# A change to a kernel

A Trainium2 kernel in Tile. Each change is traced through the code before it is run; then its result is given, and at the end why.

## The inputs

From the reference program:

~~~python
D_MODEL = 1024
BATCH = 1
SEQ = 512
DEPTH = 2
CHUNK = 64
N_MIXERS = 2
N_MAMBA = (DEPTH + 1) // 2
N_RWKV = DEPTH // 2
N_VRES = max(N_RWKV - 1, 0)
D_FF = 2816
FFN_HALF = 0.5
NORM_EPS = 1e-6
N_NORMS = 6
M_EXPAND = 2
M_D_INNER = M_EXPAND * D_MODEL
M_HEADDIM = 64
M_HEADS = M_D_INNER // M_HEADDIM
M_GROUPS = 8
M_HPG = M_HEADS // M_GROUPS
M_D_STATE = 128
M_D_CONV = 4
M_CONV_DIM = M_D_INNER + 2 * M_GROUPS * M_D_STATE
M_D_IN_PROJ = M_D_INNER + M_CONV_DIM + M_HEADS
M_DT_MIN = 0.001
M_DT_MAX = 0.1
M_NORM_EPS = 1e-5
R_HEAD = 64
R_HEADS = D_MODEL // R_HEAD
R_DECAY_LORA = 64
R_AAA_LORA = 64
R_MV_LORA = 32
R_GATE_LORA = 128
R_N_SHIFT = 6
R_LNX_EPS = 64e-5
R_L2_EPS = 1e-12
kernel_name = "hybrid_mamba2_rwkv7_macaron_sandwich"
_first_inputs = setup_inputs
_narrow_inputs = setup_inputs
~~~

The reference program's inputs, by name, type and shape:

~~~text
x: float32 [1, 512, 1024]
norms: float32 [2, 6, 1024]
ffn_w_in: float32 [2, 2, 1024, 5632]
ffn_w_out: float32 [2, 2, 2816, 1024]
m_in_proj: float32 [1, 1024, 6176]
m_conv_w: float32 [1, 4, 4096]
m_conv_b: float32 [1, 4096]
m_dt_bias: float32 [1, 32]
m_A_log: float32 [1, 32]
m_D: float32 [1, 32]
m_norm_w: float32 [1, 2048]
m_out_proj: float32 [1, 2048, 1024]
r_mix: float32 [1, 6, 1024]
r_w_rkv: float32 [1, 3, 1024, 1024]
r_w_o: float32 [1, 1024, 1024]
r_w0: float32 [1, 1024]
r_w1: float32 [1, 1024, 64]
r_w2: float32 [1, 64, 1024]
r_a0: float32 [1, 1024]
r_a1: float32 [1, 1024, 64]
r_a2: float32 [1, 64, 1024]
r_v0: float32 [0, 1024]
r_v1: float32 [0, 1024, 32]
r_v2: float32 [0, 32, 1024]
r_g1: float32 [1, 1024, 128]
r_g2: float32 [1, 128, 1024]
r_k_k: float32 [1, 1024]
r_k_a: float32 [1, 1024]
r_r_k: float32 [1, 16, 64]
r_lnx_w: float32 [1, 1024]
r_lnx_b: float32 [1, 1024]
~~~

## The kernel

This version passes the check below. Parts that the changes do not touch are left out, as marked.

~~~python
from contextlib import ExitStack
from itertools import chain
import numpy as np
import concourse.bass as bass
import concourse.bacc as bacc
import concourse.tile as tile
from concourse import mybir
from concourse.bass_utils import run_bass_kernel_spmd
F32 = mybir.dt.float32
F32R = mybir.dt.float32r
I32 = mybir.dt.int32
AF = mybir.ActivationFunctionType
ALU = mybir.AluOpType
ORDERED = {mybir.EngineType.Activation, mybir.EngineType.DVE, mybir.EngineType.Pool}
PSUM = bass.MemoryType.PSUM
DRAM = bass.MemoryType.DRAM
P = 128
T = 512
HT = 256
HALF = (slice(0, 256), slice(256, 512))
SLAB = 1024
D = 1024
KD = D // P
DFF = 2816
KF = DFF // P
EPS = 1e-6
# ... lines 27 to 49 left out
NP = 8
SQ = 8
S0 = "ttxxx"
S1 = "xxt"
SEQ = "s00ezN1x11NN10x110nxN00n0111222tt22NNx02x"
FIRST = "KlGlVltioHHtGGKziiGzK"
UNIT = "aagagahakkgaahtgkazvtaaoza"
UNIT_F = "afkkaghakgafgfhfafgfaavoafzttaaza"
DECAY = float(np.exp(-0.5))
REPS = 64e-5
def step(g, n=1):
# ... lines 61 to 68 stand in the diff
        self.pos = 0
        self.lo_eng = nc.vector
# ... lines 71 to 77 stand in the diff
    def _raw(self, i):
        ap = self.aps[i]
        n = ap.shape[-1]
# ... lines 81 to 107 stand in the diff
            made = i, self._parts(i, *t, self.nc.vector)
            yield
        self._send(*made)
        yield
    def _send(self, i, parts):
        for z, d in zip(parts, self.kept[i]):
            self.nc.sync.dma_start(d, z.bitcast(F32))
    def pause_after(self, n):
# ... lines 116 to 128 stand in the diff
        i = self.pos
        self.pos += 1
        self.prefetch(i)
        return self.parts[i]
class Stage:
    TAIL = 4
    def __init__(self, t, gi, scale):
# ... lines 136 to 152 stand in the diff
    def early(self, hf):
        return iter(())
# ... lines 155 to 164 stand in the diff
        for hf in range(2):
            for k in range(KD):
                self.pre_x(hf, k)
            self.ready(hf)
            for _ in self.head(hf):
                pass
    def add(self, hf, k, z):
        h = self.t.h[k][:, HALF[hf]]
        self.t.tt(h, h, z, ALU.add, self.nc.gpsimd if k % 2 else self.nc.vector)
    def body(self, nxt):
        raise NotImplementedError
class Trunk:
    def __init__(self, ctx, tc, ins, out, plan=("ffn0", "mamba", "ffn1", "ffn2", "rwkv", "ffn3")):
        nc = self.nc = tc.nc
        self.tc, self.ins = tc, ins
        self.const = ctx.enter_context(tc.tile_pool(name="const", bufs=1))
# ... lines 181 to 197 stand in the diff
        self.cst = self.const.tile([P, C_END], F32, tag="cst", name="cst")
        nc.scalar.dma_start(self.vec[:, :V_CW], ins["vec"][:, :V_CW])
        for hf in range(2):
            self.stream.load_ahead(hf + 1)
            for k in range(KD):
                nc.sync.dma_start(self.h[k][:, HALF[hf]], x[:, k, HALF[hf]])
        self.stream.load_ahead(4)
        nc.sync.dma_start(self.cst, ins["cst"])
        nc.sync.dma_start(self.vec[:, V_CW:], ins["vec"][:, V_CW:])
        self.ident = self.cst[:, C_ID:C_ID + P]
        self.ones = self.cst[:, C_ONE:C_ONE + P]
        self.tri = self.cst[:, C_TRI:C_TRI + P]
        self.fill = iter(())
        self.new_rs()
        first = stages[0]
        first.start()
        for i, st in enumerate(stages):
            st.body(stages[i + 1] if i + 1 < len(stages) else Output(self, out))
    def slot(self, name, dtype=F32):
        return self.slots.tile([P, T], dtype, tag="s", name=name)
    def bank(self, name):
        return self.ps.tile([P, T], F32, tag="ps", name=name)
    def mm(self, out, lhsT, rhs, start, stop=True):
        self.nc.tensor.matmul(out, lhsT, rhs, start=start, stop=stop, skip_group_check=True)
    def mm3(self, out, w, x, start, stop):
        self.mm(out, w[0], x[0], start, False)
        self.mm(out, w[0], x[1], False, False)
        self.mm(out, w[1], x[0], False, stop)
    def parts(self, t):
        hh, hl = self.slot("hh", F32R), self.slot("hl", F32R)
        self.nc.scalar.copy(hh, t)
        self.nc.vector.tensor_tensor(out=hl, in0=t, in1=hh.bitcast(F32), op=ALU.subtract)
        return hh, hl
    def tt(self, out, a, b, op, eng=None):
        (eng or self.nc.vector).tensor_tensor(out=out, in0=a, in1=b, op=op)
    def stt(self, out, a, s, b, op0, op1):
        self.nc.vector.scalar_tensor_tensor(out=out, in0=a, scalar=s, in1=b, op0=op0, op1=op1)
    def rsqrt(self, y, x):
        for _ in self.rsqrt_steps(y, x):
            step(self.fill)
# ... lines 238 to 244 stand in the diff
        self.tt(t, g, g, ALU.mult)
        self.stt(t, t, -3.562951, x, ALU.mult, ALU.mult)
        self.stt(g, t, 1.50227, g, ALU.add, ALU.mult)
        yield
        self.tt(t, g, g, ALU.mult)
        self.stt(t, t, 64.0 / 9.0, x, ALU.mult, ALU.mult)
        yield
        self.stt(t, t, -10.0 / 3.0, t, ALU.add, ALU.mult)
        self.stt(y, t, 5.0, g, ALU.add, ALU.mult)
        yield
    def new_rs(self):
        self.rs_bank = self.bank("rs_bank")
    def row_sums(self, ssq, nb, acc=None):
        acc = self.rs_bank if acc is None else acc
        for b in range(nb):
# ... lines 260 to 269 stand in the diff
    def row_spread(self, r, nb, rb=None):
        rb = self.rs_bank[:, HT:] if rb is None else rb
        for b in range(nb):
            self.mm(rb[:, b * P:(b + 1) * P], r[:, b:b + 1].broadcast_to([P, P]), self.ident, start=(b == 0))
        return rb
    def squares(self, hf, step, eng=None):
        res = []
        for k in range(KD):
            s2, h = self.slot("sq")[:, :HT], self.h[k][:, HALF[hf]]
            if k % 2 and not eng:
                self.tt(s2, h, h, ALU.mult)
            else:
                self.nc.scalar.square(s2, h)
            if k % step:
                self.tt(res[-1], res[-1], s2, ALU.add, eng or (self.nc.vector if hf else self.nc.gpsimd))
# ... lines 285 to 291 stand in the diff
        deep = tail == 8 < nk
        whole = wide or not (side or deep)
        place, pairs, banks = {}, {}, []
        def by_tile(ms):
            for m in ms:
                b = self.bank(f"acc{m}")
                banks.append(b)
                for hf in range(2):
                    place[hf, m] = b[:, HALF[hf]]
        def by_half(hf, mps):
            for mp in mps:
                b = pairs[hf, mp] = self.bank(f"acc{hf}{mp}")
                for j in range(2):
                    place[hf, 2 * mp + j] = b[:, HALF[j]]
        if whole:
            by_tile(range(2 * len(mps)))
        else:
            for hf in range(1 if side else 2):
                by_half(hf, mps)
        one_half = bool(side) and not wide
        side = side or iter(())
        def cols(m, k):
            c = (k % 2 * 4 + m % 4 if wide else m) * P
            return slice(c, c + P)
        def mm(hf, m, k, w, x):
            c = cols(m, k)
            self.mm3(place[hf, m], [a[:, c] for a in w], [a[:, HALF[hf]] for a in x],
                     k == 0 and (hf, m // 2) in pairs and m % 2 == 0, k == nk - 1)
        def mm_all(m, k, w, x):
            c = cols(m, k)
            self.mm3(banks[m], [a[:, c] for a in w], x, k == 0, k == nk - 1)
        slab = lambda k: self.stream.get() if k % 2 == 0 or not wide else ws[-1]
        ws, xs = [], []
        order = ExitStack()
        if wide:
            order.enter_context(self.tc.manual_schedule(engines=ORDERED))
        for k in range(nk):
            if deep and k == nk - tail:
                self.stream.pause_after(tail)
            if not deep or k < nk - tail:
                ws.append(slab(k))
            xs.append(get(k))
            if k < nk - tail:
                for m in range(2 * len(mps)):
                    if whole:
                        mm_all(m, k, ws[-1], xs[-1])
                    else:
# ... lines 339 to 344 stand in the diff
                    step(side)
        for _ in side:
            pass
        order.close()
        def products(hf, ms):
            for m in ms:
                for k in range(nk - tail, nk):
                    mm(hf, m, k, ws[k], xs[k])
        def across(hf, mps, ks=range(0 if wide else nk - tail, nk)):
            for k in ks:
                if k == len(ws):
                    ws.append(slab(k))
                for mp in mps:
                    for m in (2 * mp, 2 * mp + 1):
                        mm(hf, m, k, ws[k], xs[k])
        tg, sqs = [[], []], [None, None]
        def square(sq, hf, m):
            nc.scalar.square(sq[:, HALF[m % 2]], place[hf, m])
        def squared(hf, mp, sq=None):
            if sq is None:
# ... lines 365 to 371 left out
            if mp:
                self.tt(sq, sqs[hf], sq, ALU.add, eng)
            if mp == 3:
                self.tt(sq[:, HALF[0]], sq[:, HALF[0]], sq[:, HALF[1]], ALU.add)
# ... lines 376 to 379 left out
        def scale_tile(hf, m):
            if m % 2 == 0:
                tg[hf].append(self.slot("tg"))
            g = self.vec[:, gi * 8 + m:gi * 8 + m + 1]
            nc.vector.tensor_scalar(out=tg[hf][m // 2][:, HALF[m % 2]], in0=place[hf, m], scalar1=g, scalar2=None,
                                    op0=ALU.mult)
        def evac(hf, mp):
            squared(hf, mp)
            scaled(hf, mp)
# ... lines 389 to 395 stand in the diff
                v = tg[hf][mp].rearrange("p (j t) -> p j t", j=2)
                self.tt(v, v, rb.unsqueeze(1).broadcast_to([P, 2, HT]), ALU.mult)
            times(0)
            if last:
                times(1)
            yield
            for mp in range(4):
                for k in (2 * mp, 2 * mp + 1):
                    nxt.add(hf, k, tg[hf][mp][:, HALF[k % 2]])
                if mp < 3 - last:
                    times(mp + 1 + last)
                for k in (2 * mp, 2 * mp + 1):
                    nxt.pre_x(hf, k)
                yield
            yield from nxt.early(hf)
        def run(ops):
            for i in ops:
# ... lines 413 to 416 left out
                elif i in "012":
                    nxt.pair(int(i))
                elif i in "st":
                    self.stream.lo_eng = nc.vector if i == "s" else nc.gpsimd
                    self.stream.parts_ahead(len(self.stream.parts) - self.stream.pos + 1)
                    self.stream.lo_eng = nc.vector
                else:
                    if i == "N":
                        self.fill = xa
                    step({"x": xa, "y": xb, "q": pb}.get(i, nb))
                    self.fill = iter(())
        with self.tc.manual_schedule(engines=ORDERED):
            if wide:
# ... lines 430 to 435 left out
                self.stream.pause_after(nk // 2)
# ... lines 437 to 441 left out
                for i in range(4):
                    across(1, (2,), range(i * nk // 4, (i + 1) * nk // 4))
# ... lines 444 to 447 left out
                self.stream.parts_ahead(4)
                evac(1, 3)
            else:
                if one_half:
                    by_half(1, mps)
                for mp in range(4):
                    if deep and mp % 2 == 0:
                        across(0, (mp, mp + 1))
                    elif tail < min(nk, 8):
# ... lines 457 to 473 left out
                for mp in range(4):
                    if deep:
                        for i in range(2):
                            ks = nk - tail + 4 * i
# ... lines 478 to 483 left out
                        if mp == 2:
                            self.stream.resume()
                            self.stream.hold = True
                            xa, xb, pb, nb = nxt.mixing(0), nxt.mixing(1), nxt.products(), norm(1)
# ... lines 488 to 492 left out
            self.stream.hold = True
            if deep:
                with self.tc.manual_schedule(engines=ORDERED | {mybir.EngineType.PE}):
                    run(SEQ)
                    for i in range((nxt.HEAD + nxt.MORE) // 2):
                        while nxt.done[i] < KD:
                            nxt.pair(i)
                    for _ in chain(xa, nb, xb, pb):
                        pass
            else:
                ha, nb = nxt.head(0), norm(1)
                step(na)
                nxt.ready(0)
                step(ha, 2)
                step(nb)
                step(ha, 2)
                step(nb)
                for _ in range(5):
                    step(ha)
                    step(nb)
                rows = next(iter(nxt.rows), iter(()))
                step(rows)
                self.stream.prefetch(self.stream.pos)
                nxt.ready(1)
                hb = nxt.head(1)
                step(hb, 5)
                step(rows)
                for _ in hb:
                    pass
            if not deep:
                self.stream.hold = False
                self.stream.prefetch()
    def proj(self, outs, x, t0, n, m=P, step=P, first=True, side=None):
        for k in range(KD):
            for o, w, c in outs:
                self.mm3(o, [a[:, c + k * step: c + k * step + m] for a in w], [a[:, t0:t0 + n] for a in x[k]],
                         first and k == 0, k == KD - 1)
            if side and k in (3, 7):
                next(side, None)
class Output(Stage):
    def __init__(self, t, out):
        self.t, self.nc, self.rows = t, t.nc, []
        self.o = out.rearrange("p (k t) -> p k t", k=KD)
    def add(self, hf, k, z):
        self.t.tt(z, z, self.t.h[k][:, HALF[hf]], ALU.add, self.nc.gpsimd if k % 2 else self.nc.vector)
        (self.nc.scalar if hf and k % 2 == 0 else self.nc.sync).dma_start(self.o[:, k, HALF[hf]], z)
    def pre_x(self, hf, k):
        pass
    def ready(self, hf):
        pass
    def head(self, hf):
# ... lines 544 to 552 stand in the diff
            self.hw = [t.stream.get() for _ in range(2 * self.HEAD)]
            self.hb, self.hid = [], {}
        banks = [t.bank("head") for _ in range(self.HEAD)]
        self.hb.append(banks)
        for k in range(KD):
            for j in range(self.HEAD):
                for i in range(2):
                    ms = slice(k * P, (k + 1) * P)
                    t.mm3(banks[j][:, HALF[i]], [a[:, ms] for a in self.hw[2 * j + i]],
                          [a[:, HALF[hf]] for a in self.x[k]], k == 0 and i == 0, k == KD - 1)
            yield
    def start(self):
        t = self.t
        t.stream.hold = True
        self.hb, self.hid, self.hw = [[t.bank("head") for _ in range(self.HEAD)] for _ in HALF], {}, []
        def tile(hf, m):
            for k in range(KD):
                t.mm3(self.hb[hf][m // 2][:, HALF[m % 2]], [a[:, k * P:(k + 1) * P] for a in self.hw[m]],
                      [a[:, HALF[hf]] for a in self.x[k]], k == 0 and m % 2 == 0, k == KD - 1)
        for hf in range(2):
            for k in range(KD):
                self.pre_x(hf, k)
                if hf == 0 and k in (1, 7):
                    self.hw.append(t.stream.get())
            for m in range(2):
                tile(hf, m)
        for m in range(2, 2 * self.HEAD):
            self.hw.append(t.stream.get())
            for hf in range(2):
                tile(hf, m)
        self.ready(0)
        self.ready(1)
        t.stream.hold = False
# ... lines 586 to 600 stand in the diff
                self.gate(j, HALF[hf], HT, [b[:, HALF[0]], b[:, HALF[1]]])
        def between():
            step(self.rows[1])
            yield
            gates(0)
            yield
            yield
            step(self.rows[1])
            gates(1)
# ... lines 610 to 630 stand in the diff
        return [ins["mdt"]] + [ins["min"][j] for j in range(48)] + [ins["mout"][j] for j in range(16)]
    def head(self, hf):
        t = self.t
        if hf == 0:
            self.hw = [t.stream.get() for _ in range(4)]
            self.dtb, self.xb, self.hb = t.bank("dt"), t.bank("x0"), []
        b = t.bank("head")
        self.hb.append(b)
        for k in range(KD):
            x = [a[:, HALF[hf]] for a in self.x[k]]
            t.mm3(self.dtb[:MH, HALF[hf]], [a[:, k * MH:(k + 1) * MH] for a in self.hw[0]], x,
                  k == 0 and hf == 0, k == KD - 1)
            for i in range(2):
                t.mm3(b[:, HALF[i]], [a[:, k * P:(k + 1) * P] for a in self.hw[1 + i]], x,
                      k == 0 and i == 0, k == KD - 1)
            t.mm3(self.xb[:, HALF[hf]], [a[:, k * P:(k + 1) * P] for a in self.hw[3]], x,
                  k == 0 and hf == 0, k == KD - 1)
            yield
    def softplus(self, out, x, n):
        t, nc = self.t, self.nc
        sm = lambda nm: t.small.tile([P, P], F32, tag="sp_" + nm, name=nm, bufs=1)[:, :n]
        e, s, q, p = sm("e"), sm("s"), sm("q"), sm("p")
        t.stt(e, x, -1.0, x, ALU.mult, ALU.max)
        nc.scalar.activation(e, e, AF.Exp, scale=-1.0)
        nc.vector.tensor_scalar(out=s, in0=e, scalar1=2.0, scalar2=None, op0=ALU.add)
# ... lines 656 to 659 left out
        for d in (15, 13, 11, 9, 7, 5, 3):
            t.stt(p, p, 1.0 / d, q, ALU.add, ALU.mult)
        t.stt(p, p, 1.0, s, ALU.add, ALU.mult)
        nc.vector.tensor_scalar(out=e, in0=x, scalar1=0.0, scalar2=None, op0=ALU.max)
        t.stt(out, p, 2.0, e, ALU.mult, ALU.add)
    def body(self, nxt):
        t, nc = self.t, self.nc
        vec, rs = t.vec, self.rs
        sm = lambda nm: t.small.tile([P, P], F32, tag="m_" + nm, name=nm, bufs=1)
        rows_d = t.dram.tile([2, MH, T], F32, tag="mrows", name="mrows")
        yn_d = t.dram.tile([2 * MG, P, T], F32, tag="myn", name="myn")
# ... lines 671 to 673 left out
        def conv(raws):
            a = [t.slot("conv") for _ in raws]
            w = lambda ti, j: vec[:, V_CW + ti * 4 + j: V_CW + ti * 4 + j + 1]
            for z, (raw, ti) in zip(a, raws):
                nc.scalar.activation(z, raw, AF.Identity, scale=w(ti, 3), bias=vec[:, V_CB + ti: V_CB + ti + 1])
            yield
            for z, (raw, ti) in zip(a, raws):
                for s in (1, 2, 3):
                    t.stt(z[:, s:], raw[:, :T - s], w(ti, 3 - s), z[:, s:], ALU.mult, ALU.add)
            yield
            for z in a:
                nc.scalar.activation(z, z, AF.Silu)
            yield a
        def scaled(bank):
            r = t.slot("raw")
            t.tt(r, bank, rs, ALU.mult)
            return r
        def start():
            yield
            step(self.rows[1])
            yield
            nc.scalar.activation(ea[:, :MH], vec[:, V_AL:V_AL + MH], AF.Exp)
            step(self.rows[1])
            dtr = t.slot("dtr")[:MH]
            t.tt(dtr, self.dtb[:MH], rs[:MH], ALU.mult)
            nc.vector.tensor_scalar(out=dtr, in0=dtr, scalar1=vec[:MH, V_DT:V_DT + 1], scalar2=None, op0=ALU.add)
            raw0 = [t.slot("raw") for _ in range(2)]
            for i in range(2):
                for hf in range(2):
                    t.tt(raw0[i][:, HALF[hf]], self.hb[hf][:, HALF[i]], rs[:, HALF[hf]], ALU.mult)
# ... lines 704 to 711 left out
            t.stt(c4(da), c4(dt), -1.0, ea[:, :MH].unsqueeze(1).broadcast_to([P, 4, MH]), ALU.mult, ALU.mult)
# ... lines 713 to 727 left out
            t.tt(ee, pa[:, P:2 * P], acum, ALU.subtract)
            nc.scalar.activation(ee, ee, AF.Exp)
            nc.scalar.activation(eend, pa[:, P:2 * P], AF.Exp)
            load(0)
# ... lines 732 to 736 left out
            xf = next(xc)
            for z in zs:
                nc.scalar.activation(z, z, AF.Silu)
            yield bcf + xf + zs
        rows, erows = {}, {}
        def load(g):
            rows[g], erows[g] = [], []
            for h in range(4 * g, 4 * g + 4):
                for i, lst in ((0, rows), (1, erows)):
                    lst[g].append(t.slot("row"))
                    nc.sync.dma_start(lst[g][-1], rows_d[i, h:h + 1, :].broadcast_to([P, T]))
        def ssd(g, Bf, Cf, x0, x1, z0, z1):
            heads = range(4 * g, 4 * g + 4)
            hs = slice(4 * g, 4 * g + 4)
            rw, er = rows.pop(g), erows.pop(g)
# ... lines 752 to 755 left out
            for c in range(4):
                cs = slice(c * P, (c + 1) * P)
                t.mm(pcb[:, cs], Bf[:, cs], Cf[:, cs], c == 0)
            bt, cb = t.slot("bt"), t.slot("cb")
            nc.scalar.copy(bt, pb)
# ... lines 761 to 763 left out
            for cp in range(2):
                px = t.bank("xT")
                for c in range(2):
                    for q, xf in enumerate((x0, x1)):
                        nc.tensor.transpose(px[:, (2 * c + q) * P:(2 * c + q + 1) * P],
                                            xf[:, (2 * cp + c) * P:(2 * cp + c + 1) * P], t.ident)
# ... lines 770 to 776 left out
            for hl, h in enumerate(heads):
                r = rw[hl]
                for c in range(4):
                    nc.vector.tensor_scalar(out=r[:, c * P:(c + 1) * P], in0=r[:, c * P:(c + 1) * P],
                                            scalar1=acum3[:, c, h:h + 1], scalar2=0.0, op0=ALU.subtract, op1=ALU.min)
                nc.scalar.activation(r, r, AF.Exp)
            for r, e in zip(rw, er):
# ... lines 784 to 787 left out
            for c in range(3):
# ... lines 789 to 791 left out
                if c == 0:
                    nc.scalar.copy(s, pst[:, :256])
                else:
                    v = lambda z: z.rearrange("p (h d) -> p h d", h=4)
                    t.tt(v(s), v(st[-1]), eend3[:, c, hs].unsqueeze(2).broadcast_to([P, 4, 64]), ALU.mult)
                    t.tt(s, s, pst[:, :256], ALU.add)
# ... lines 798 to 800 left out
            for q, (xf, zf) in enumerate(((x0, z0), (x1, z1))):
                py = t.bank("y")
                for c in range(4):
                    for part in range(2):
                        if part and not c:
                            continue
# ... lines 807 to 815 left out
                t.stt(y, xf, vec[:, V_D + 2 * g + q: V_D + 2 * g + q + 1], py, ALU.mult, ALU.add)
                t.tt(y, y, zf, ALU.mult, nc.gpsimd)
                s2 = t.slot("sq")
                nc.scalar.square(s2, y)
                ys.append(y)
                sqs.append(s2)
            if g + 1 < MG:
                load(g + 1)
            t.tt(sqs[0], sqs[0], sqs[1], ALU.add, nc.gpsimd)
# ... lines 825 to 827 left out
            r = t.row_rstd(4, 1.0 / 256, MEPS, ga)
            yield
            rb = t.row_spread(r, 4, t.bank("g_rb"))
            for q in range(2):
                nw = vec[:, V_NW + 2 * g + q: V_NW + 2 * g + q + 1]
                t.stt(ys[q], ys[q], nw, rb, ALU.mult, ALU.mult)
                nc.sync.dma_start(yn_d[2 * g + q], ys[q])
            yield
        def project(side=None):
# ... lines 837 to 840 left out
        def ahead(loads, parts):
# ... lines 842 to 847 left out
        order = ExitStack()
        order.enter_context(t.tc.manual_schedule(engines=ORDERED))
        t.stream.lo_eng = nc.gpsimd
        first = start()
        next(first)
        last = project(first)
        o = project(first)
        for _ in range(2):
            first.send(last)
            last, o = o, project()
# ... lines 858 to 885 left out
        def get(k):
            ahead(k + 5, k + 3)
            return yp[k]
# ... lines 889 to 895 left out
class Rwkv(Stage):
    HEAD = 4
    MORE = 2
    TAIL = 8
    def slabs(self):
# ... lines 901 to 908 left out
    def early(self, hf):
# ... lines 910 to 922 left out
    def mix(self, i, sl, xs, head=False):
        t, nc, prev = self.t, self.nc, None
        a, b = max(sl.start, 1), sl.stop
        def split(k, m, x):
# ... lines 927 to 948 left out
    def mixing(self, hf):
        t = self.t
        sl = HALF[hf]
# ... lines 952 to 974 left out
    def keys(self, hf, k, i=None):
        t, sl = self.t, HALF[hf]
# ... lines 977 to 981 left out
    def body(self, nxt):
        t, nc = self.t, self.nc
        vec = t.vec
# ... lines 985 to 1019 left out
        t.stream.split_ahead = 3
        t.stream.pause_after(27 - len(self.pk))
        def col_sums(acc, j, sq, np=NP):
            n = sq.shape[1]
            t.mm(acc[:2 * np, :n], sel[:, 16 * j:16 * j + 2 * np], sq, j == 0, j == np - 1)
        def zeros():
            rs = t.slot("rh", F32R), t.slot("rl", F32R)
# ... lines 1027 to 1052 left out
        def low_weights():
# ... lines 1054 to 1056 left out
            for z in (self.om, vec[:, V_MIX:V_MIX + 48]):
                m = z.rearrange("p (i k) -> p k i", k=KD)[:, :, 1::3]
                parts = []
# ... lines 1060 to 1076 left out
        order = ExitStack()
        order.enter_context(t.tc.manual_schedule(engines=ORDERED))
        t.stream.hold = True
# ... lines 1080 to 1094 left out
        hid = t.slot("lh")
# ... lines 1096 to 1101 left out
        t.stream.hold = False
        t.stream.prefetch()
        step(ka, 3)
        for _ in mx:
# ... lines 1106 to 1134 left out
        def decay(i):
            sg, al, e, _ = st[i]
# ... lines 1137 to 1140 left out
        def operands(i):
            en, al, e, rows = st.pop(i)
            k = ks.pop(i)
            ar = t.stream.split.tile([P, SLAB], F32, tag="whi", name="ars")
            bk = t.stream.split.tile([P, SLAB], F32, tag="wlo", name="bks")
            kr, m = t.slot("kr"), t.slot("m")
            nc.scalar.activation(m, al, AF.Identity, scale=hka[:, i:i + 1], bias=ka1[:, i:i + 1])
            nc.scalar.activation(al, al, AF.Identity, scale=-0.5, bias=half[:, 0:1])
            t.stt(kr, k, nkk[:, i:i + 1], rows, ALU.mult, ALU.mult)
            t.tt(m, m, k, ALU.mult, nc.gpsimd)
            t.tt(far(bk), qs(m), qs(en), ALU.mult, nc.gpsimd)
            a4, k4, e4 = near(ar), qs(kr), qs(e)
            t.tt(a4[:, :, :, 1:], k4[:, :, :, 1:], e4[:, :, :, :63], ALU.mult)
            nc.scalar.copy(a4[:, :, :, 0:1], k4[:, :, :, 0:1])
            b5 = abd[i % 2].rearrange("p (q s h t) -> p q s h t", q=4, s=2, h=2)
            for h in range(2):
                hp = slice(h * 64, h * 64 + 64)
                nc.scalar.copy(b5[hp, :, :, h, :], a4[hp])
            t.tt(al, al, kr, ALU.mult)
            t.tt(near(bk), qs(al), qs(en), ALU.mult)
            nc.scalar.copy(epc[:, i, :], c8(e)[:, :, 63])
            st[i] = ar, bk, e
# ... lines 1163 to 1174 left out
        def keep(i, pm):
            gs = t.slot("gs")
            nc.scalar.copy(gs, pm)
            nc.sync.dma_start(gd[:, :, i, :], gs.rearrange("p (c t) -> p c t", c=4))
        def invert():
            tm = [t.stream.raw.tile([P, 32, 32], F32, tag="raw", name="tm") for _ in range(2)]
# ... lines 1181 to 1191 left out
            for s in range(1, 31):
                n = 31 - s
                for b in range(2):
                    t3 = tp[:, b, :s * n].rearrange("p (r t) -> p r t", r=s)
# ... lines 1196 to 1207 left out
        def buffers(gq):
            z2 = [t.stream.split.tile([P, SLAB], F32, tag=tag, name="arb") if gq else
                  t.stream.raw.tile([P, SLAB], F32, tag="raw", name="arb") for tag in ("whi", "wlo")]
# ... lines 1211 to 1217 left out
        units = {}
        part = lambda z, il: z[il // 2][:, (il % 2) * 256:(il % 2 + 1) * 256]
        def load(cq, gq):
            un = units[cq, gq] = {"ar": [], "bk": []}
            for j in range(2):
                for nm, src in (("ar", ard), ("bk", bkd)):
                    z = t.slot(nm)
                    nc.sync.dma_start(z.rearrange("p (i x) -> p i x", i=2), src[cq, gq, :, 2 * j:2 * j + 2, :])
                    un[nm].append(z)
            for il in range(4):
                for h in range(2):
                    hp = slice(64 * h, 64 * h + 64)
                    nc.sync.dma_start(arb[gq][il][hp].rearrange("p (c h t) -> p c h t", c=2, h=2)[:, :, h, :],
                                      ard[cq, gq, hp, il, :].rearrange("p (c t) -> p c t", c=2))
# ... lines 1232 to 1242 left out
        def prep(cq, gq):
# ... lines 1244 to 1344 left out
        for n in range(2 * NP):
# ... lines 1346 to 1385 left out
            if n >= 2 * NP - 2:
                if n == 2 * NP - 2:
                    side = prep(0, 0)
                steps("ggvhhkkk" if n % 2 else "gg")
        for _ in inv:
            pass
        gh, y_n = [], []
        def gates():
# ... lines 1394 to 1396 left out
            hid = t.slot("lg")
# ... lines 1398 to 1401 left out
        def places():
            for gq in range(2):
                inverses(0, gq)
                yield
            y_n.extend(zeros() for _ in range(2))
            yield
        second = prep(0, 1)
        side = {**side, **{c.upper(): z for c, z in second.items()}, "l": gates(), "i": places()}
        def advance(cq, gq):
# ... lines 1411 to 1415 left out
            for c2 in range(2):
# ... lines 1417 to 1429 left out
                xs = t.slot("xs")
# ... lines 1431 to 1438 left out
                for il in range(4):
                    cs = slice(il * P, (il + 1) * P)
# ... lines 1441 to 1458 left out
        def finish(hf):
            sl = HALF[hf]
            acc = t.bank("vacc")
# ... lines 1462 to 1469 left out
            ms, r = (t.slot(nm)[:2 * NP, :HT] for nm in ("ms", "rr"))
# ... lines 1471 to 1488 left out
        def split(i, sl):
# ... lines 1490 to 1494 left out
        with t.tc.manual_schedule(engines=ORDERED | {mybir.EngineType.PE}):
            steps(FIRST)
            for j in range(NP - 1):
# ... lines 1498 to 1501 left out
                side = prep(*us[j + 1]) if j else second
                steps(UNIT if j < 4 else UNIT_F, a=advance(*us[j]), f=fin)
        t.stream.resume()
        for _ in fin:
# ... lines 1506 to 1509 left out
        def last():
# ... lines 1511 to 1517 left out
def layouts(inputs):
# ... lines 1519 to 1525 left out
    tiles = w[:, :6144].reshape(KD, P, 48, P).transpose(2, 1, 0, 3)
    order = []
# ... lines 1528 to 1545 left out
    sl = lambda v: v.reshape(KD, P, -1).transpose(1, 0, 2).reshape(P, -1)
# ... lines 1547 to 1552 left out
    one = lambda m: m.astype(np.float32)
    strict, incl, same = one(i < j), one(i <= j), np.kron(np.eye(2), np.ones((64, 64))).astype(np.float32)
# ... lines 1555 to 1565 left out
        np.eye(P, dtype=np.float32), np.ones((P, P), np.float32), np.triu(np.ones((P, P), np.float32)),
    ], axis=1)
    return {k: np.ascontiguousarray(v) for k, v in a.items()}
def kernel(**inputs):
    nc = bacc.Bacc("TRN2", target_bir_lowering=False, num_devices=1)
    arrays = layouts(inputs)
    ins = {k: nc.dram_tensor(f"in_{k}_dram", v.shape, mybir.dt.from_np(v.dtype), kind="ExternalInput").ap()
# ... lines 1573 to 1579 left out
~~~

## The check

Each version is built for the chip and then run in the instruction-level simulator with its race detector on. The run must end, and the outputs must be finite and agree with the reference within bounds. A version can fail by a data race, a semaphore race, a deadlock, NaN or inf, wrong values, a read of memory that it has not written, or a refusal by the build. The simulator fills memory that was never written with NaN and refuses most reads of bytes that still belong to an earlier tile. Tile gives a tile its slot at its first write; tiles of one tag take their slots in the order in which the code first writes them, while other ready work may be reordered; a deadlock over slots is found when the kernel is built. The race detector takes semaphore waits and drains, with what follows from them, as order. Queue order serves between TensorE's matmuls and transposes, except in the row-tile case below; on another engine it does not order a compute instruction's write after an earlier compute instruction's read, whatever the distance. It also counts as data races, when nothing orders them, two engines on one PSUM bank and 32-partition quadrant, reads included; two matmuls from different row tiles of one tiling mode into one bank and quadrant; and two Pool instructions in which different Q7 cores both read or both write the same 16 partitions, the cores being counted from each operand's start partition. A wait on an engine's compute instruction covers its earlier compute instructions. Most reads of SBUF or PSUM bytes last written under another tensor's name are refused, padding included.

## Change 1, to the kernel above

~~~diff
--- before.py
+++ after.py
@@ -61,8 +61,8 @@
     for _ in range(n):
         next(g, None)
 class Stream:
-    def __init__(self, nc, raw, split, dram, aps, stored, ahead=6, split_ahead=4):
-        self.nc, self.raw, self.split, self.aps = nc, raw, split, aps
+    def __init__(self, nc, raw, split, dram, aps, stored, own, ahead=6, split_ahead=4):
+        self.nc, self.raw, self.split, self.aps, self.own = nc, raw, split, aps, own
         self.kept = {i: [dram.tile([P, SLAB], F32, tag=f"{z}{i}", name=f"{z}_d") for z in ("khi", "klo")]
                      for i in range(stored[0], stored[0] + stored[1])}
         self.loaded, self.parts = [], []
@@ -71,7 +71,7 @@
         self.ahead, self.split_ahead = ahead, split_ahead
         self.limit = len(aps)
         self.hold = False
-    def _load(self, upto):
+    def load(self, upto):
         while len(self.loaded) < min(upto + 1, self.limit):
             i = len(self.loaded)
             self.loaded.append(None if i in self.kept else self._raw(i))
@@ -81,27 +81,33 @@
         t = self.raw.tile([P, SLAB], F32, tag="raw", name=f"raw{i}")
         self.nc.sync.dma_start(t[:, :n], ap)
         return t, n
-    def _places(self, i):
+    def places(self, i=""):
         return [self.split.tile([P, SLAB], F32R, tag=z, name=f"{z}{i}") for z in ("whi", "wlo")]
     def _parts(self, i, t, n, eng):
-        hi, lo = self._places(i)
+        hi, lo = self.places(i)
         self.nc.scalar.copy(hi[:, :n], t[:, :n])
         eng.tensor_tensor(out=lo[:, :n], in0=t[:, :n], in1=hi[:, :n].bitcast(F32), op=ALU.subtract)
         return hi, lo
     def _split(self, upto):
         while len(self.parts) < min(upto + 1, self.limit):
             i = len(self.parts)
-            self._load(i)
+            if i in self.own:
+                self.parts.append(None)
+                continue
+            self.load(i)
             if i in self.kept:
-                parts = self._places(i)
+                parts = self.places(i)
                 for z, d in zip(parts, self.kept[i]):
                     self.nc.sync.dma_start(z.bitcast(F32), d)
             else:
                 parts = self._parts(i, *self.loaded[i], self.lo_eng)
             self.parts.append(parts)
-    def store(self):
+    def raws(self, i):
+        self.load(i + 1)
+        return [t for t, _ in self.loaded[i:i + 2]]
+    def store(self, first, n):
         made = None
-        for i in self.kept:
+        for i in list(self.kept)[first:first + n]:
             t = self._raw(i)
             if made:
                 self._send(*made)
@@ -116,13 +122,13 @@
         self.limit = self.pos + n
     def resume(self):
         self.limit = len(self.aps)
-        self._load(self.pos + 3)
+        self.load(self.pos + 3)
     def prefetch(self, i=None):
         i = self.pos - 1 if i is None else i
-        self._load(i if self.hold else i + self.ahead)
+        self.load(i if self.hold else i + self.ahead)
         self._split(i if self.hold else i + self.split_ahead)
     def load_ahead(self, n):
-        self._load(self.pos - 1 + n)
+        self.load(self.pos - 1 + n)
     def parts_ahead(self, n):
         self._split(self.pos - 1 + n)
     def get(self):
@@ -136,17 +142,22 @@
         self.t, self.nc, self.gi, self.scale, self.rows = t, t.nc, gi, scale, []
     def slabs(self):
         raise NotImplementedError
+    def own(self):
+        return ()
     def pre_x(self, hf, k):
         t, sl = self.t, HALF[hf]
         if hf == 0:
             if k == 0:
                 self.x, self.sqs, self.rows = [], [], []
                 self.rs = t.slot("rs")
+                self.gamma = self.factors()
             self.x.append((t.slot("xh", F32R), t.slot("xl", F32R)))
-        g = t.vec[:, self.gi * 8 + k: self.gi * 8 + k + 1]
+        g = self.gamma[:, k:k + 1]
         xh, xl = self.x[k]
         self.nc.scalar.mul(xh[:, sl], t.h[k][:, sl], g)
         t.stt(xl[:, sl], t.h[k][:, sl], g, xh[:, sl].bitcast(F32), ALU.mult, ALU.subtract)
+    def factors(self):
+        return self.t.vec[:, self.gi * 8:self.gi * 8 + 8]
     def ready(self, hf):
         self.sqs.append(self.t.squares(hf, SQ, None if hf else self.nc.gpsimd))
         self.rows.append(self.rms_rows(hf))
@@ -155,10 +166,14 @@
     def rms_rows(self, hf):
         t = self.t
         t.row_sums(self.sqs[hf], 2)
-        r = t.row_rstd(2, 1.0 / D, EPS)
+        r = t.row_rstd(2, 1.0 / D, EPS, keep=self.keep(hf))
         yield
-        self.nc.scalar.copy(self.rs[:, HALF[hf]], t.row_spread(r, 2))
+        self.spread(self.rs[:, HALF[hf]], t.row_spread(r, 2))
         yield
+    def keep(self, hf):
+        return None
+    def spread(self, out, rows):
+        self.nc.scalar.copy(out, rows)
     def head(self, hf):
         raise NotImplementedError
     def start(self):
@@ -181,17 +196,20 @@
         self.small = ctx.enter_context(tc.tile_pool(name="small", bufs=4))
         self.ps = ctx.enter_context(tc.tile_pool(name="ps", bufs=8, space=PSUM))
         self.dram = ctx.enter_context(tc.tile_pool(name="dram", bufs=1, space=DRAM))
-        raw = ctx.enter_context(tc.tile_pool(name="raw", bufs=4))
+        raw = ctx.enter_context(tc.tile_pool(name="raw", bufs=5))
         split = ctx.enter_context(tc.tile_pool(name="split", bufs=8))
         self.slots = ctx.enter_context(tc.tile_pool(name="slots", bufs=56))
         make = {"ffn": Ffn, "mam": Mamba, "rwk": Rwkv}
         gis = {"ffn0": 0, "mamba": 2, "ffn1": 4, "ffn2": 6, "rwkv": 8, "ffn3": 10}
         stages = [make[p[:3]](self, gis[p], 0.5 if p[0] == "f" else 1.0) for p in plan]
         slabs = [s.slabs() for s in stages]
-        at = [p[:3] for p in plan].index("rwk")
+        base = [sum(map(len, slabs[:i])) for i in range(len(plan))]
+        own = set()
+        for b, s in zip(base, stages):
+            s.base = b
+            own |= {b + i for i in s.own()}
         self.stream = Stream(nc, raw, split, self.dram, [ap for z in slabs for ap in z],
-                             (sum(map(len, slabs[:at])) + 9, 16))
-        self.store = iter(self.stream.store())
+                             (base[plan.index("rwkv")] + 9, 16), own)
         self.h = [self.slot("h") for _ in range(KD)]
         x = ins["x"].rearrange("p (k t) -> p k t", k=KD)
         self.vec = self.const.tile([P, V_END], F32, tag="vec", name="vec")
@@ -238,7 +256,7 @@
     def rsqrt_steps(self, y, x):
         nc = self.nc
         p, n = x.shape
-        t, g = (self.slot(nm)[:p, :n] if n > 64 else self.small.tile([P, 64], F32, tag=nm, name=nm)[:p, :n]
+        t, g = (self.slot(nm)[:p, :n] if n > 32 else self.small.tile([P, 32], F32, tag=nm, name=nm)[:p, :n]
                 for nm in ("rs_t", "rs_g"))
         nc.vector.tensor_scalar(out=g.bitcast(I32), in0=x.bitcast(I32), scalar1=-0.5, scalar2=float(0x5E8239ED),
                                 op0=ALU.mult, op1=ALU.add)
@@ -260,10 +278,13 @@
             for j, s in enumerate(ssq):
                 self.mm(acc[:, b:b + 1], s[:, b * P:(b + 1) * P], self.ones[:, 0:1],
                         start=(b == 0 and j == 0), stop=(j == len(ssq) - 1))
-    def row_rstd(self, nb, mean, eps, acc=None):
+    def row_rstd(self, nb, mean, eps, acc=None, keep=None):
         acc = self.rs_bank if acc is None else acc
-        ms = self.small.tile([P, 32], F32, tag="ms", name="ms")[:, :nb]
-        self.nc.vector.tensor_scalar(out=ms, in0=acc[:, :nb], scalar1=mean, scalar2=eps, op0=ALU.mult, op1=ALU.add)
+        ms = self.small.tile([P, 32], F32, tag="ms", name="ms")[:, :nb] if keep is None else keep
+        if isinstance(eps, float):
+            self.nc.vector.tensor_scalar(out=ms, in0=acc[:, :nb], scalar1=mean, scalar2=eps, op0=ALU.mult, op1=ALU.add)
+        else:
+            self.stt(ms, acc[:, :nb], mean, eps, ALU.mult, ALU.add)
         r = self.small.tile([P, 32], F32, tag="rr", name="rr")[:, :nb]
         self.rsqrt(r, ms)
         return r
@@ -285,7 +306,7 @@
             else:
                 res.append(s2)
         return res
-    def out_phase(self, get, nk, gi, scale, nxt, side=None, wide=False):
+    def out_phase(self, get, nk, gi, scale, nxt, side=None, wide=False, eps=None, more=iter(())):
         nc = self.nc
         mps = range(2) if wide else range(4)
         tail = nk if side and not wide else 0 if wide else nxt.TAIL
@@ -339,6 +360,8 @@
                         for hf in range(2):
                             mm(hf, m, k, ws[-1], xs[-1])
                 step(side)
+                if k % 2:
+                    step(more)
             elif one_half:
                 for m in range(KD):
                     mm(0, m, k, ws[-1], xs[-1])
@@ -389,7 +412,7 @@
         last = isinstance(nxt, Output)
         def norm(hf):
             self.row_sums([sqs[hf]], 2)
-            r = self.row_rstd(2, 1.0 / D / scale ** 2, EPS / scale ** 2)
+            r = self.row_rstd(2, 1.0 / D / scale ** 2, eps[hf] if eps else EPS / scale ** 2)
             yield
             rb = self.row_spread(r, 2)
             def times(mp):
@@ -544,9 +567,25 @@
         return iter(())
 class Ffn(Stage):
     HEAD = 2
+    OWN = 5
+    KEPT = (0, 1, KF - 2, KF - 1)
     def slabs(self):
         f = {0: 0, 4: 1, 6: 2, 10: 3}[self.gi]
         return [self.t.ins["win"][f, j] for j in range(2 * KF)] + [self.t.ins["wout"][f, j] for j in range(KF)]
+    def own(self):
+        return range(2 * self.OWN, 2 * KF)
+    def factors(self):
+        t = self.t
+        g = t.small.tile([P, KD], F32, tag="gamma", name="gamma", bufs=2)
+        self.nc.vector.tensor_scalar(out=g, in0=t.vec[:, self.gi * 8:self.gi * 8 + 8], scalar1=-1.0, scalar2=None,
+                                     op0=ALU.mult)
+        self.eps = []
+        return g
+    def keep(self, hf):
+        self.eps.append(self.t.small.tile([P, 2], F32, tag="eps", name="eps"))
+        return self.eps[hf]
+    def spread(self, out, rows):
+        self.nc.scalar.mul(out, rows, -1.0)
     def head(self, hf):
         t = self.t
         if hf == 0:
@@ -586,15 +625,38 @@
         t.stream.prefetch()
     def gate(self, j, sl, n, gu):
         t = self.t
-        g, u = t.slot("g")[:, :n], t.slot("u")[:, :n]
+        g = t.slot("g")[:, :n]
         if j not in self.hid:
             self.hid[j] = t.slot("hid")
         t.tt(g, gu[0], self.rs[:, sl], ALU.mult)
         self.nc.scalar.activation(g, g, AF.Silu)
-        t.tt(u, gu[1], self.rs[:, sl], ALU.mult)
-        t.tt(self.hid[j][:, sl], g, u, ALU.mult)
+        t.stt(self.hid[j][:, sl], gu[1], -1.0, g, ALU.mult, ALU.mult)
+    def park(self, j):
+        if j not in self.KEPT:
+            self.nc.sync.dma_start(self.hid_d[j], self.hid.pop(j))
+    def fetch(self, j):
+        if j < KF and j not in self.hid:
+            self.hid[j] = self.t.slot("hid")
+            self.nc.sync.dma_start(self.hid[j], self.hid_d[j])
+    def sums(self, k):
+        t, nc = self.t, self.nc
+        f = []
+        for q in (k, k + 4):
+            f.append(t.slot("xf"))
+            nc.scalar.mul(f[-1], t.h[q], self.gamma[:, q:q + 1])
+        (y11, y12), (y21, y22) = ([z[:, sl] for sl in HALF] for z in f)
+        ts = [t.slot("tf") for _ in range(2)]
+        (t1, t2), (t3, t4) = ([z[:, sl] for sl in HALF] for z in ts)
+        t.tt(t1, y11, y12, ALU.subtract)
+        t.tt(t3, y22, y12, ALU.subtract)
+        t.stt(t2, y22, -1.0, t1, ALU.mult, ALU.subtract)
+        t.stt(t4, y21, -1.0, t2, ALU.mult, ALU.subtract)
+        for z in ts:
+            self.tsum.append(t.parts(z))
     def body(self, nxt):
-        t = self.t
+        t, nc = self.t, self.nc
+        self.hid_d = t.dram.tile([KF, P, T], F32, tag=f"hid{self.gi}", name="hid_d")
+        self.tsum, self.w = [], {}
         def gates(hf):
             for j in range(self.HEAD):
                 b = self.hb[hf][j]
@@ -610,21 +672,137 @@
         for _ in self.rows[0]:
             pass
         side = between()
+        prep = None
         order = ExitStack()
         order.enter_context(t.tc.manual_schedule(engines=ORDERED))
-        for j in range(self.HEAD, KF):
+        t.stream.limit = self.base + 2 * self.OWN + 2
+        for j in range(self.HEAD, self.OWN):
             gu = []
             for i in range(2):
                 gu.append(t.bank("gu"))
                 t.proj([(gu[i], t.stream.get(), 0)], self.x, 0, T, side=side)
-            if j == self.HEAD:
-                order.close()
-            if self.gi == 6:
-                step(t.store)
-            if j == KF - 1:
-                early = [t.parts(self.hid[k]) for k in range(2)]
+            for k in {self.HEAD: (0,), self.HEAD + 1: (1, 2), self.HEAD + 2: (3,)}.get(j, ()):
+                self.sums(k)
+            if j == self.OWN - 1:
+                t.stream.limit = len(t.stream.aps)
+                prep = self.operands(j + 1)
+                step(prep, 3)
             self.gate(j, slice(0, T), T, gu)
-        t.out_phase(lambda k: early[k] if k < 2 else t.parts(self.hid[k]), KF, self.gi + 1, self.scale, nxt)
+            self.park(j)
+        order.close()
+        with t.tc.manual_schedule(engines=ORDERED | {mybir.EngineType.PE}):
+            self.units(prep)
+        t.out_phase(self.get, KF, self.gi + 1, self.scale, nxt, eps=self.eps_out(), more=self.store())
+    def store(self):
+        first, n = {0: (0, 6), 4: (6, 5), 6: (11, 5)}.get(self.gi, (0, 0))
+        return self.t.stream.store(first, n) if n else iter(())
+    def eps_out(self):
+        for e in self.eps:
+            self.nc.vector.tensor_scalar(out=e, in0=e, scalar1=EPS / self.scale ** 2, scalar2=None, op0=ALU.mult)
+        return self.eps
+    def get(self, k):
+        self.fetch(k + 4)
+        return self.first[k] if k < len(self.first) else self.t.parts(self.hid.pop(k))
+    def operands(self, j):
+        t, nc = self.t, self.nc
+        gate, up = t.stream.raws(self.base + 2 * j)
+        a11, a12, a21, a22 = gate[:, :T], gate[:, T:], up[:, :T], up[:, T:]
+        sums = [t.stream.raw.tile([P, SLAB], F32, tag="raw", name="sums") for _ in range(2)]
+        s1, s2, s3, s4 = (z[:, c:c + T] for z in sums for c in (0, T))
+        t.stream.load(self.base + 2 * j + 3)
+        (g_h, g_l), (u_h, u_l), (s_h, s_l), (r_h, r_l) = w = [t.stream.places() for _ in range(4)]
+        self.w[j] = {1: (w[0], 0), 2: (w[0], T), 4: (w[1], 0), 5: (w[2], 0), 6: (w[2], T), 7: (w[3], 0), 3: (w[3], T)}
+        def low(lo, x, hi):
+            t.tt(lo, x, hi.bitcast(F32), ALU.subtract)
+        nc.scalar.copy(g_h, gate)
+        t.tt(s1, a21, a22, ALU.add)
+        t.tt(s2, s1, a11, ALU.add)
+        yield
+        nc.scalar.copy(s_h, sums[0])
+        t.tt(s3, a11, a21, ALU.add)
+        t.tt(s4, a12, s2, ALU.add)
+        yield
+        nc.scalar.copy(u_h[:, :T], a22)
+        low(g_l, gate, g_h)
+        low(u_l[:, :T], a22, u_h[:, :T])
+        yield
+        low(s_l, sums[0], s_h)
+        nc.scalar.copy(r_h, sums[1])
+        low(r_l, sums[1], r_h)
+        yield
+    def units(self, prep):
+        t, nc = self.t, self.nc
+        A, B = HALF
+        xs = {1: [[z[:, A] for z in self.x[k]] for k in range(4)], 2: [[z[:, A] for z in self.x[k + 4]] for k in range(4)],
+              3: [[z[:, B] for z in self.x[k + 4]] for k in range(4)]}
+        for q, o, sl in ((5, 0, A), (6, 0, B), (7, 1, A), (4, 1, B)):
+            xs[q] = [[z[:, sl] for z in self.tsum[2 * k + o]] for k in range(4)]
+        self.x, self.tsum = [], []
+        one, two, side, diff = {}, {}, {}, {}
+        def product(j, q, out, first, last):
+            if j not in self.w:
+                return
+            (hi, lo), c = self.w[j].pop(q)
+            for k in range(4):
+                cs = slice(c + k * P, c + (k + 1) * P)
+                t.mm3(out(j), [hi[:, cs], lo[:, cs]], xs[q][k], first and k == 0, last and k == 3)
+        r1, r2, r5 = lambda j: one[j][:, A], lambda j: two[j][:, A], lambda j: two[j][:, B]
+        inside = lambda j: self.OWN <= j < KF
+        self.first = []
+        for _ in prep:
+            pass
+        for j in range(self.OWN, KF + 2):
+            y, z = j - 1, j - 2
+            if inside(j):
+                one[j], two[j], side[j], diff[j] = t.bank("one"), t.bank("two"), t.slot("side"), t.slot("diff")[:, A]
+                product(j, 1, r1, True, False)
+                nc.scalar.copy(side[j][:, A], r1(j))
+            if inside(y):
+                t.tt(diff[y], diff[y], r1(y), ALU.add)
+            if inside(j):
+                product(j, 5, r5, True, False)
+                nc.scalar.copy(diff[j], r5(j))
+            if inside(z):
+                g = side[z]
+                t.tt(g, two[z], g, ALU.add)
+                t.tt(g, g, self.rs, ALU.mult)
+            nxt = self.operands(j + 1) if inside(j + 1) else self.out_parts(j)
+            step(nxt)
+            if inside(y):
+                product(y, 4, r1, False, True)
+            if inside(z):
+                nc.scalar.activation(g, g, AF.Silu)
+            step(nxt)
+            if inside(j):
+                product(j, 6, r1, False, False)
+                product(j, 2, r2, False, True)
+                nc.scalar.copy(side[j][:, B], r1(j))
+            step(nxt)
+            if inside(z):
+                hid = self.hid[z] = t.slot("hid")
+                t.tt(hid[:, A], g[:, A], r1(z), ALU.mult)
+                t.tt(hid[:, B], g[:, B], diff[z], ALU.mult)
+                self.park(z)
+                for d in (one, two, side, diff):
+                    del d[z]
+            if inside(y):
+                product(y, 3, r5, False, True)
+            step(nxt)
+            if inside(j):
+                product(j, 7, r1, False, False)
+    def out_parts(self, j):
+        t, n = self.t, 2 * (j - KF + 1)
+        t.stream.pos = self.base + 2 * KF
+        if j > KF:
+            return
+        for i in range(2):
+            self.fetch(2 + n + i)
+            t.stream.load_ahead(n + i + 2)
+            t.stream.parts_ahead(n + i + 1)
+            yield
+            if j == KF:
+                self.first.append(t.parts(self.hid.pop(i)))
+            yield
 class Mamba(Stage):
     def slabs(self):
         ins = self.t.ins
~~~

### Trace

1. The hunks in order:
 - `Stream`: takes `own`; `_load`/`_places` are renamed; `_split` appends `None` for owned indices; `raws(i)` returns two raw tiles; `store(first, n)` is sliced.
 - `Stage`: `own`, `factors`, `keep` and `spread` hooks; `gamma` replaces the direct `vec` column.
 - `Trunk`: pool `raw` 4 to 5 buffers; `base` and `own` computed; `store` iterator dropped.
 - `rsqrt_steps`: small tiles [P,64] to [P,32]. `row_rstd`: `keep` and a tensor `eps`.
 - `out_phase`: `eps`, `more`.
 - `Ffn`: negated gamma, negated `rs`, kept mean squares, `park`/`fetch` through DRAM `hid_d`, `sums`, `operands`, `units`, `out_parts`.
 - Tags and tile names touched include: tags `raw`, `whi`, `wlo`, `gamma`, `eps`; in the slots' one tag `s` the names `hid`, `side`, `diff`, `xf`, `tf`; in the PSUM tag `ps` the names `one`, `two`.

2. Signs and algebra. The stage holds y = -b, where b = gamma*h. `sums` gives t1 = y11-y12, t2 = -y22-t1, t3 = y22-y12, t4 = -y21-t2. With the gate row negated, Winograd's P1 = a11*y11, P2 = a12*y21, P3 = s4*y22, P5 = s1*t1, P6 = s2*t2 and P7 = s3*t3 all come out with a plus, and the product with t4 is -P4, which the recipe subtracts. So `one[:, A]` runs P1, P1+P6, +P7, then c21. `diff` is P5 + U3 = c22. `two` plus `side` is c11 (negated gate) in A and c12 in B. Does the gate sign recover? `spread` uses `scalar.mul(out, rows, -1.0)`, and `t.tt(g, g, self.rs, ALU.mult)` restores it. The algebra holds.

3. Is the missing `rs` on the up half an error? `hid` is now larger by 1/rs per token, and the down projection keeps that factor per token. The output norm uses `eps[hf]`, which is EPS/scale² times the kept mean square (mean + EPS = 1/rs²). Thus rsqrt(mean(o²)+EPS/rs²) equals the original normalised value. `keep` returns [P,2], the layout of `acc[:, :2]`. This closes.

4. PSUM flags. `product(j, 1, r1, True, ...)` starts bank `one`; only its A half is used. `product(j, 5, r5, True, ...)` starts bank `two`; by the Trainium skill's PSUM page `first_mm` clears the bits over the whole 2 KiB bank, so product 2, issued later with no start into the A half, overwrites and then accumulates. Product 3 adds to the B half, whose bits are set. No group is cleared in mid-flight.

5. Split pool: 8 slots per tag. `operands(j)` writes g, s, u, r in `whi`. At trip j the live sets are w[j] (4) and w[j-1] (4). w[j-1]'s gate and sum tiles end with products 1, 2, 5, 6 at trip j-1. Its `u` ends at `product(y, 4, ...)`, which stands before the step that writes `u_h`; its `r` ends at `product(y, 3, ...)`, before the step that writes `r_h`. Eight slots suffice at trips 6, 12 and 20.

6. Raw pool: 5 slots, one tag. The lines, in code order:
 `gate, up = t.stream.raws(self.base + 2 * j)`
 `sums = [t.stream.raw.tile(... tag="raw", name="sums") for _ in range(2)]`
 `t.stream.load(self.base + 2 * j + 3)`
 then, on the first step, `t.tt(s1, a21, a22, ALU.add)`.
 The `sums` tiles are requested before the load but get their slots at their first write. `load` runs `self.nc.sync.dma_start(t[:, :n], ap)` at once, so the next two slabs are written first.

7. First trip, j = OWN = 5, entered at j = OWN-1 of the head loop with `step(prep, 3)`. Does the limit stop the load? Until then `t.stream.limit = self.base + 2 * self.OWN + 2` allowed indices up to base+11. Just before `prep` is made, `t.stream.limit = len(t.stream.aps)` removes the cap. `load(base+13)` fills while `len(self.loaded) < base+14`. Indices base+12 and base+13 are not in `kept` (those belong to the rwkv slabs), so each is a real `_raw` tile with a DMA.

8. First-write order in tag `raw` from here: raw10, raw11 (loaded before or by `raws`), raw12, raw13, sums[0] (by `s1`), sums[1] (by `s3`). Earlier raws 0 to 9 have all been split by that point and can be released. Count at `t.tt(s3, a11, a21, ALU.add)`: raw10, raw11, raw12, raw13, sums[0] hold five slots. sums[1] is the sixth tile.

9. Can any of the five be released before `s3`?
 - raw10 (gate): still read by `s3` (a11), `t.tt(s4, a12, s2, ALU.add)` and `low(g_l, gate, g_h)`. `s3` and `s4` write sums[1] themselves.
 - raw11 (up): read by `s3` itself (a21), and by `nc.scalar.copy(u_h[:, :T], a22)` later.
 - sums[0]: read by `s4` through s2, and by `low(s_l, sums[0], s_h)`.
 - raw12, raw13: read first by `operands(6)`, made in `units` after `for _ in prep: pass`.
 Every holder waits on an instruction that needs sums[1], or on `operands(6)`. For `operands(6)`, all readers of its gate and up include its own s3, which writes a still later tile of the tag. So no reordering releases a slot: `s3` waits for a slot that only `s3`/`s4` can free.

10. Could the loads be held back so that sums[1] goes before raw13? They are on the sync queue, outside `ORDERED`, but tiles of one tag are first written in code order, and both DMAs precede `s1`. If the slots had been given at `tile()` the order would be raw10, raw11, sums[0], sums[1], raw12, with raw13 waiting for raw10, and five would do. The code's write order denies that reading. At a middle trip, j = 12, the same count arises (raw24, 25, 26, 27, sums, sums), and at j = 21 with the wout slabs base+44 and base+45.

11. Remaining places, briefly. `small` at [P,32]: calls above 32 columns take `slot` tiles, so shapes fit. `hid_d` is written by `park` before `fetch` reads it, and KEPT (0, 1, 20, 21) stays in SBUF. Store slices (0,6), (6,5), (11,5) cover all 16 kept indices. `store` draws raw tiles one at a time in `out_phase`, whose left-out lines do not bear on step 9. The total of SBUF cannot be formed because the const widths are left out.

12. Weighing. The arithmetic, PSUM starts, split slots and DRAM copies stand. The raw tag needs six tiles live at `s3` with five slots, on every schedule, in the first FFN. The cycle is found when the slots are assigned at build time, ahead of any run. The forecast is a slot deadlock.

Verdict before the run: it deadlocks (chance of passing: 10 in 100).

### Result

The version deadlocked.

~~~text
DeadlockException: Deadlock detected!
Tile sums_786 (needed by I-803, InstTensorTensor from kernel.py::250) is waiting for a slot of tag 'raw' of pool 'raw' (bufs=5); all of that tag's slots are held by raw10_504, raw11_560, raw12_787, raw13_789, sums_785.
If the tiles on a line above must be live at the same time, raise bufs= for their tag or give some of them another tag.
  line 1753, in kernel: with tile.TileContext(nc) as tc, ExitStack() as ctx:
~~~

## Trying a fix

Step 9 of the trace holds: sums_786, needed by I-803, is the sums[1] that `s3` writes, and raw12_787 and raw13_789 were first written ahead of both sums. The repair must write `sums` before `load(self.base + 2 * j + 3)` runs; a sixth buffer would cost another 4 KiB per partition.

~~~diff
--- before.py
+++ after.py
@@ -710,5 +710,4 @@
         sums = [t.stream.raw.tile([P, SLAB], F32, tag="raw", name="sums") for _ in range(2)]
         s1, s2, s3, s4 = (z[:, c:c + T] for z in sums for c in (0, T))
-        t.stream.load(self.base + 2 * j + 3)
         (g_h, g_l), (u_h, u_l), (s_h, s_l), (r_h, r_l) = w = [t.stream.places() for _ in range(4)]
         self.w[j] = {1: (w[0], 0), 2: (w[0], T), 4: (w[1], 0), 5: (w[2], 0), 6: (w[2], T), 7: (w[3], 0), 3: (w[3], T)}
@@ -722,4 +721,5 @@
         t.tt(s3, a11, a21, ALU.add)
         t.tt(s4, a12, s2, ALU.add)
+        t.stream.load(self.base + 2 * j + 3)
         yield
         nc.scalar.copy(u_h[:, :T], a22)
~~~

With the load after `s4`, the order is raw10, raw11, both sums, raw12: five slots. raw13 waits only for raw10, whose last reader `low(g_l, gate, g_h)` needs no later raw tile. Later trips repeat the count, because the old sums are read out before the next trip. The risk is a second fault behind the first: the `s` slots, the order of the `wout` slabs or left-out code. The pool sizes are unchanged, so a pass is likelier than not. Chance of passing: 77 in 100.

The patched version passed the check.

The pass confirms that five slots serve when the load stands after `s4`, at the first call and at later trips; the patched version was not run on a chip. The patch cures the fault. It gives up part of the early loading: the next pair's second slab now waits for `low(g_l, gate, g_h)`. The "must" before the patch is too strong: by the same count, holding back only raw13 until both `sums` are written would need five slots as well. Giving the `sums` tiles a tag of their own is another place to mend, if SBUF has room. Holding back only raw13 was not run.

## Why change 1 failed

The deciding rule comes from the check's description: a tile gets its slot at its first write, and the first writes of one tag keep code order. Before the change, the FFN stages put only slabs in the tag `raw`, and each was read out by its own split or store; the printed `tm` and `arb` tiles of that tag belong to `Rwkv`. In the FFN stages no `raw` tile's release therefore depended on the first write of a later `raw` tile. The change adds the two `sums` tiles there, and they are computed from slabs that still hold their slots.

On a chip. The build stops while the instructions are being ordered, so no program exists and nothing reaches a chip.

The trace in hindsight. The forecast was right. Steps 8 and 9 decided it, and both hold. Step 5 lists the live sets wrongly, though eight slots do suffice: at trip j only `u` and `r` of w[j-1] remain, and the tiles being written are those of w[j+1]. The result bears out step 10 on when a slot is given: sums_786 carries a lower number than raw12_787 and raw13_789, yet those two hold slots and it does not. The order that step 10 describes, with both sums ahead of raw12, is the one that the patched version writes, and it passed with five slots. Step 11 leaves some `out_phase` lines and the space total open; the verdict did not rest on them. The failing build stopped at the first trip, so the later trips counted in step 10 were never tried with the old order.

To carry over. When scratch tiles join a tag that also serves prefetched loads, list the tag's tiles in order of first write rather than of request, and check at each first write that the slots cover that tile and every earlier one whose release waits for it.
